# A change to a kernel

A Trainium2 kernel in Tile. Each change is traced through the code before it is run; then its result is given, and at the end why.

## The inputs

From the reference program:

~~~python
D_MODEL = 1024
BATCH = 1
SEQ = 1024
DEPTH = 2
CONV_WIDTH_MIX = D_MODEL // 2
CONV_GROUPS = 8
CONV_K = 3
DIFF_HEADS = 4
DIFF_HEAD_DIM = 64
DIFF_WIDTH = DIFF_HEADS * 2 * DIFF_HEAD_DIM
IN_WIDTH = 3 * CONV_WIDTH_MIX + 3 * DIFF_WIDTH
SPLITS = [CONV_WIDTH_MIX, 2 * CONV_WIDTH_MIX, 3 * CONV_WIDTH_MIX,
          3 * CONV_WIDTH_MIX + DIFF_WIDTH, 3 * CONV_WIDTH_MIX + 2 * DIFF_WIDTH]
Q_BLOCK = 128
ROPE_THETA = 10000.0
SUBLN_EPS = 1e-5
RWKV_HEAD = 64
RWKV_HEADS = D_MODEL // RWKV_HEAD
LORA_DECAY = 64
LORA_AAA = 64
LORA_MV = 32
LORA_GATE = 160
GN_EPS = 64e-5
D_FF = 2816
FFN_CONV_K = 3
DN_ALPHA = (2 * DEPTH) ** 0.25
DN_BETA = (8 * DEPTH) ** -0.25
LN_EPS = 1e-5
N_EVEN = (DEPTH + 1) // 2
N_ODD = DEPTH // 2
kernel_name = 'hybrid_shortconv_diffattn_rwkv7_deepnorm'
~~~

The reference program's inputs, by name, type and shape:

~~~text
x: float32 [1, 1024, 1024]
ev_w_in: float32 [1, 1024, 3072]
ev_conv_w: float32 [1, 3, 512]
ev_lam_q1: float32 [1, 64]
ev_lam_k1: float32 [1, 64]
ev_lam_q2: float32 [1, 64]
ev_lam_k2: float32 [1, 64]
ev_subln_g: float32 [1, 128]
ev_w_out: float32 [1, 1024, 1024]
rw_mix: float32 [1, 6, 1024]
rw_w_r: float32 [1, 1024, 1024]
rw_w_k: float32 [1, 1024, 1024]
rw_w_v: float32 [1, 1024, 1024]
rw_w_o: float32 [1, 1024, 1024]
rw_w0: float32 [1, 1024]
rw_w1: float32 [1, 1024, 64]
rw_w2: float32 [1, 64, 1024]
rw_a0: float32 [1, 1024]
rw_a1: float32 [1, 1024, 64]
rw_a2: float32 [1, 64, 1024]
rw_g1: float32 [1, 1024, 160]
rw_g2: float32 [1, 160, 1024]
rw_k_k: float32 [1, 1024]
rw_k_a: float32 [1, 1024]
rw_r_k: float32 [1, 16, 64]
rw_gn_g: float32 [1, 1024]
rw_gn_b: float32 [1, 1024]
rw_v0: float32 [0, 1024]
rw_v1: float32 [0, 1024, 32]
rw_v2: float32 [0, 32, 1024]
ffn_w_up: float32 [2, 1024, 5632]
ffn_conv_w: float32 [2, 3, 5632]
ffn_conv_b: float32 [2, 5632]
ffn_w_down: float32 [2, 2816, 1024]
ln1_g: float32 [2, 1024]
ln1_b: float32 [2, 1024]
ln2_g: float32 [2, 1024]
ln2_b: float32 [2, 1024]
~~~

## The kernel

This version passes the check below. Parts that the changes do not touch are left out, as marked.

~~~python
import itertools
import math
from contextlib import ExitStack
import numpy as np
import concourse.bass as bass
import concourse.tile as tile
from concourse import mybir
from concourse._compat import with_exitstack
F32 = mybir.dt.float32
F32R = mybir.dt.float32r
AF = mybir.ActivationFunctionType
ALU = mybir.AluOpType
AX = mybir.AxisListType
P = 128
T = 1024
D = 1024
KT = D // P
FF = 2816
NC = FF // P
ALPHA = 4.0 ** 0.25
LN_EPS = 1e-5
GN_EPS = 64e-5
SUB_EPS = 1e-5
LAM_INIT = 0.8 - 0.6 * math.exp(-0.0)
DECAY_C = math.exp(-0.5)
NEG = -1.0e30
AHEAD = 1500
FILL0 = (1, 1, 1, 1, 2, 2, 2, 2)
LOADS = (2, 0, 0, 6)
OPS = (1, 2, 2, 2, 0, 2, 2, 3)
FILL2 = (1, 1, 1, 1, 2, 2, 2, 2)
FILL3 = (3, 2, 1, 0, 0, 0, 0, 0)
_cols = {}
_n = 0
for _name, _w in (
    ("conv", 12), ("subg", 1),
    ("f0w", 132), ("f0b", 44), ("f1w", 132), ("f1b", 44),
    ("mix", 48), ("w0", 8), ("a0", 8), ("kk", 8), ("ka", 8), ("rk", 8), ("gng", 8), ("gnb", 8),
    ("l0g", 8), ("l0b", 8), ("l1g", 8), ("l1b", 8), ("l2g", 8), ("l2b", 8),
):
    _cols[_name] = (_n, _w)
    _n += _w
NPAR = _n
class Kern:
    def __init__(self, ctx, tc, ins, out):
        self.ctx, self.tc, self.nc = ctx, tc, tc.nc
        self.ins, self.out = ins, out
        nc = self.nc
        self.uid = 0
        self.pu = ctx.enter_context(tc.tile_pool(name="pu", bufs=40))
        self.pw = ctx.enter_context(tc.tile_pool(name="pw", bufs=6))
        self.pr = ctx.enter_context(tc.tile_pool(name="pr", bufs=2))
        self.ph = ctx.enter_context(tc.tile_pool(name="ph", bufs=2))
        self.ps = ctx.enter_context(tc.tile_pool(name="ps", bufs=4))
        self.pc = ctx.enter_context(tc.tile_pool(name="pc", bufs=1))
        self.pA = ctx.enter_context(tc.tile_pool(name="pA", bufs=2, space=bass.MemoryType.PSUM))
        self.pB = ctx.enter_context(tc.tile_pool(name="pB", bufs=4, space=bass.MemoryType.PSUM))
        self.pd = ctx.enter_context(tc.tile_pool(name="pd", bufs=1, space=bass.MemoryType.DRAM))
        self.par = self.pc.tile([P, NPAR], F32, name="par")
        self.ident = self.pc.tile([P, P], F32, name="ident")
        self.mhalf = self.pc.tile([P, 16], F32, name="mhalf")
        nc.vector.memset(self.mhalf, -0.5)
    def nm(self, s):
        self.uid += 1
        return f"{s}_{self.uid}"
    def U(self, s="u", dt=F32, shape=(P, 1024)):
        return self.pu.tile(list(shape), dt, tag="u", name=self.nm(s))
    def W(self, s="w", dt=F32R):
        return self.pw.tile([P, 1024], dt, tag="w", name=self.nm(s))
    def RAW(self, s="raw"):
        return self.pr.tile([P, 1024], F32, tag="raw", name=self.nm(s))
    def H(self, s="h"):
        return self.ph.tile([P, 512], F32, tag="h", name=self.nm(s))
    def S(self, w, s="s", tag=None, bufs=None):
        kw = {"bufs": bufs} if bufs else {}
        return self.ps.tile([P, w], F32, tag=tag or f"s{w}", name=self.nm(s), **kw)
    def A(self, s="psA"):
        return self.pA.tile([P, 1024], F32, tag="A", name=self.nm(s))
    def B(self, s="psB"):
        return self.pB.tile([P, 512], F32, tag="B", name=self.nm(s))
    def pc_(self, name, i=0):
        o, w = _cols[name]
        return self.par[:, o + i:o + i + 1]
    def split(self, raw, hi, lo):
        self.nc.scalar.copy(hi, raw)
        self.nc.vector.tensor_sub(lo, raw, hi.bitcast(F32))
    def load_split(self, src, alloc, s="w"):
        raw = self.RAW()
        self.nc.sync.dma_start(raw, src)
        hi, lo = alloc(s + "h", F32R), alloc(s + "l", F32R)
        self.split(raw, hi, lo)
        return hi, lo
    def load_split2(self, src, alloc, s="w", eng=None):
        raw = self.U(s + "r")
        self.nc.sync.dma_start(raw, src)
        hi, lo = alloc(s + "h", F32R), alloc(s + "l", F32R)
        if eng is None:
            self.nc.scalar.copy(hi, raw)
        else:
            eng.tensor_copy(hi, raw)
        self.nc.vector.tensor_sub(lo, raw, hi.bitcast(F32))
        return hi, lo
    def mm3(self, ps, ah, al, bh, bl, first, last):
        nc = self.nc
        nc.tensor.matmul(ps, ah, bh, start=first, stop=False)
        nc.tensor.matmul(ps, ah, bl, start=False, stop=False)
        nc.tensor.matmul(ps, al, bh, start=False, stop=last)
    def split_half(self, src, s="x"):
        t = self.U(s, F32R)
        self.nc.scalar.copy(t[:, :512], src)
        self.nc.vector.tensor_sub(t[:, 512:], src, t[:, :512].bitcast(F32))
        return t
    def col_tile(self, ps, wh, wl, xs, h):
        for kt in range(KT):
            ks = slice(kt * P, kt * P + P)
            x = xs[h][kt]
            self.mm3(ps, wh[:, ks], wl[:, ks], x[:, :512], x[:, 512:], kt == 0, kt == KT - 1)
    def ln_stats(self, r):
        nc = self.nc
        st = self.S(12, "bst")
        for j in range(2):
            nc.vector.bn_stats(st[:, j * 6:j * 6 + 6], r[:, j * 512:j * 512 + 512])
        mv = self.S(2, "mv")
        nc.vector.bn_aggr(mv, st)
        rs = self.S(1, "rstd")
        nc.gpsimd.tensor_scalar(rs, mv[:, 1:2], 1.0, LN_EPS, ALU.mult, ALU.add)
        nc.gpsimd.tensor_tensor(rs, rs, self.mhalf[:, 0:1], op=ALU.pow)
        return mv, rs
    def ln_norm(self, r):
        mv, rs = self.ln_stats(r)
        self.nc.vector.tensor_scalar(r, r, mv[:, 0:1], rs, ALU.subtract, ALU.mult)
        return r
    def bc_row(self, src_row, scale=None):
        t = self.U("bc")
        self.nc.sync.dma_start(t, src_row.broadcast_to([P, D]))
        if scale is not None:
            self.nc.gpsimd.tensor_scalar(t, t, scale, 0.0, ALU.mult, ALU.add)
        return t
    def ln_affine(self, dst, z, gbc, bbc, eng):
        eng.tensor_tensor(dst, z, gbc, op=ALU.mult)
        eng.tensor_tensor(dst, dst, bbc, op=ALU.add)
    def to_channels(self, zs, half, gname, bname, xs=None, xf=None):
        nc = self.nc
        hs = slice(half * 512, half * 512 + 512)
        for kt in range(KT):
# ... lines 146 to 224 left out
        ws = []
        for kt in range(KT):
# ... lines 227 to 242 left out
    def mixer0(self, then):
        nc, ins = self.nc, self.ins
        win = ins["win"]
        load_w = lambda ct: self.load_split(win[ct], self.W, "wi")
        first = [self.load_split2(win[12 + 4 * which], self.W, "wi") for which in range(2)]
        xs = [[], []]
        for kt in range(KT):
# ... lines 250 to 258 left out
        mneg = self.pc.tile([P, P], F32, tag="sq", name="mneg")
        ones = self.pc.tile([P, 1], F32, name="ones")
# ... lines 261 to 264 left out
        subg = self.pc.tile([P, 1], F32, name="subg")
        nc.gpsimd.tensor_scalar(subg, self.pc_("subg"), 1.0 - LAM_INIT, 0.0, ALU.mult, ALU.add)
        lam = self.pc.tile([P, 4], F32, name="lam")
        def make_lam():
            lamt = self.H("lam")
            lamv = lamt[:, 0:256].rearrange("p (a b) -> p a b", b=64)
            nc.sync.dma_start(lamv, ins["lam"].broadcast_to([P, 4, 64]))
            lp = lamt[:, 256:384].rearrange("p (a b) -> p a b", b=64)
            nc.vector.tensor_mul(lp[:, 0, :], lamv[:, 0, :], lamv[:, 1, :])
            nc.vector.tensor_mul(lp[:, 1, :], lamv[:, 2, :], lamv[:, 3, :])
            nc.vector.tensor_reduce(lam[:, 0:2], lp, axis=AX.X, op=ALU.add)
            nc.scalar.activation(lam[:, 0:2], lam[:, 0:2], AF.Exp)
            nc.vector.tensor_sub(lam[:, 2:3], lam[:, 0:1], lam[:, 1:2])
            nc.vector.tensor_scalar(lam[:, 3:4], lam[:, 2:3], 1.0, LAM_INIT, ALU.mult, ALU.add)
        qk, vt = {}, {}
        yb = [None] * 4
        yS = [self.pd.tile([P, T], F32, name=f"yS{i}") for i in range(KT - 1)]
        def proj_half(w, h):
            ps = self.B("pj")
            self.col_tile(ps, w[0], w[1], xs, h)
            return ps
        def evac_qk(f, ps, h, which):
            nc.scalar.activation(f[:, h * 512:h * 512 + 512], ps, AF.Copy, scale=0.125 if which == 0 else 1.0)
        def rope(hd, which, f):
            rot = self.U("qr")
            for b in range(2):
                nc.sync.dma_start(rot[b * 64:b * 64 + 32, :], f[b * 64 + 32:b * 64 + 64, :])
                nc.sync.dma_start(rot[b * 64 + 32:b * 64 + 64, :], f[b * 64:b * 64 + 32, :])
            nc.vector.tensor_mul(f, f, cosT)
            nc.vector.tensor_mul(rot, rot, sinT)
            nc.vector.tensor_add(f, f, rot)
            hi, lo = self.U("qh", F32R), self.U("ql", F32R)
            self.split(f, hi, lo)
            qk[hd, which] = (hi, lo)
        def qk_unit(hd, which):
            w = load_w(12 + which * 4 + hd)
            f = self.U("qf")
            for h in range(2):
                evac_qk(f, proj_half(w, h), h, which)
                if h == 1:
                    rope(hd, which, f)
                yield
# ... lines 307 to 346 left out
        def scores(hd, i):
            L = (i + 1) * P
# ... lines 349 to 400 left out
        def norm_stats(hd, ts):
            sq = self.U("sq")
            v = slice(ts[0] * P, ts[-1] * P + P)
            nc.scalar.activation(sq[:, v], yb[hd][:, v], AF.Square)
            ps = self.B("ss")
            for t in ts:
                nc.tensor.matmul(ps[:, t:t + 1], sq[:, t * P:t * P + P], ones, start=True, stop=True)
            rs = self.S(8, "rs")
            v = slice(ts[0], ts[-1] + 1)
            nc.vector.tensor_scalar(rs[:, v], ps[:, v], 1.0 / P, SUB_EPS, ALU.mult, ALU.add)
            nc.gpsimd.tensor_tensor(rs[:, v], rs[:, v], self.mhalf[:, v], op=ALU.pow)
            return rs
        def norm_apply(hd, ts, rs):
            n = len(ts)
            for h in range(0, n, 4):
                m = min(4, n - h)
                ps = self.B("rb")
                for j in range(m):
                    t = ts[h + j]
                    nc.tensor.transpose(ps[:, j * P:j * P + P], rs[:, t:t + 1].broadcast_to([P, P]), self.ident)
                v = yb[hd][:, ts[h] * P:(ts[h] + m) * P]
                nc.vector.scalar_tensor_tensor(v, v, subg, ps[:, :m * P], ALU.mult, ALU.mult)
        ys = [{}, {}]
        y3 = []
        def operands(h):
            for kt in (0, 1, 2, 4, 5, 6, 3):
                f = self.RAW("yf")
                nc.sync.dma_start(f[:, :512], yS[kt][:, h * 512:h * 512 + 512])
                ys[h][kt] = self.split_half(f[:, :512], "y")
                yield
        def operand3(ts):
            if not y3:
                y3.extend(self.U("y3", F32R) for _ in range(2))
            v = slice(ts[0] * P, ts[-1] * P + P)
            self.split(yb[3][:, v], y3[0][:, v], y3[1][:, v])
        def get(kt, t):
            if kt == KT - 1:
                return tuple(y[:, t * P:t * P + P] for y in y3)
            y, o = ys[t // 4][kt], (t % 4) * P
            return y[:, o:o + P], y[:, 512 + o:512 + o + P]
        def drain(gen, n=1000):
            for _ in range(n):
                if next(gen, self) is self:
                    return
        def seq(*gens):
            for g in gens:
                yield from g
# ... lines 448 to 450 left out
        pss = [[self.B("pj") for _ in range(2)] for _ in range(2)]
        for kt in range(KT):
            ks = slice(kt * P, kt * P + P)
            for h in range(2):
                x = xs[h][kt]
                for which in range(2):
                    wh, wl = first[which]
                    self.mm3(pss[which][h], wh[:, ks], wl[:, ks], x[:, :512], x[:, 512:], kt == 0, kt == KT - 1)
        for which in range(2):
            for h in range(2):
                evac_qk(fs[which], pss[which][h], h, which)
        for which in range(2):
            drain(unit, 1)
# ... lines 464 to 466 left out
        after = then(get)
# ... lines 468 to 471 left out
        def follow(hd, i, p):
# ... lines 473 to 476 left out
            values(hd, qp)
            ts = [2 * qp, 2 * qp + 1] if hd == 3 else list(range(8)) if qp == 3 else None
            if ts:
                rs = norm_stats(hd, ts)
                def apply():
                    norm_apply(hd, ts, rs)
                    if hd == 3:
                        operand3(ts)
                    else:
                        nc.sync.dma_start(yS[4 + hd], yb[hd])
                late.append(apply)
        plan = [FILL0] * 2 + [FILL2, FILL3]
        for hd in range(4):
            for i in range(8):
# ... lines 491 to 498 left out
                if hd == 3:
                    drain(after, LOADS[i] if i < 4 else 4)
                    drain(ops, OPS[i])
        follow(*prev)
# ... lines 503 to 506 left out
    def rwkv(self, xf, then):
        nc, ins = self.nc, self.ins
# ... lines 509 to 511 left out
        der = pc.tile([P, 80], F32, name="der")
        nc.vector.tensor_scalar(der[:, 0:48], par[:, mixo:mixo + 48], -1.0, 1.0, ALU.mult, ALU.add)
        for i, n in enumerate(("w0", "a0", "ka")):
            o = _cols[n][0]
            nc.vector.tensor_scalar(der[:, 48 + 8 * i:56 + 8 * i], par[:, o:o + 8], 0.5, 0.0, ALU.mult, ALU.add)
        nc.vector.tensor_scalar(der[:, 72:80], der[:, 64:72], -1.0, 1.0, ALU.mult, ALU.add)
        onem = lambda i: der[:, i:i + 1]
        hw0, ha0, hka, omk = (lambda c: der[:, 48 + c:49 + c]), (lambda c: der[:, 56 + c:57 + c]), (lambda c: der[:, 64 + c:65 + c]), (lambda c: der[:, 72 + c:73 + c])
        ind = pc.tile([P, 2], F32, name="ind")
        nc.sync.dma_start(ind, ins["ind"])
        blk = pc.tile([P, P], F32, tag="sq", name="blk")
        nc.sync.dma_start(blk, ins["blk"])
        msk = pc.tile([P, P], F32, name="msk")
        nc.sync.dma_start(msk, ins["msk"])
        gc = pc.tile([P, 2, 2, 2, 16], F32, name="gc")
        gateS = [pd.tile([4, P, T], F32, name=f"gateS{i}") for i in range(2)]
        rTS = [pd.tile([P, T], F32, name=f"rTS{i}") for i in range(8)]
        boS = [pd.tile([P, T], F32, name=f"boS{i}") for i in range(8)]
        xfS = [pd.tile([P, T], F32, name=f"xfS{i}") for i in range(8)]
        for kt in range(KT):
            nc.sync.dma_start(xfS[kt], xf[kt])
        bvS = [pd.tile([4, P, T], F32, name=f"bvS{i}") for i in range(2)]
        vS = [pd.tile([8, P, 512], F32, name=f"vS{i}") for i in range(2)]
        aS, rS = ([pd.tile([4, P, T], F32, name=f"{n}S{i}") for i in range(2)] for n in "ar")
        bkS = [pd.tile([4, P, 2 * T], F32, name=f"bkS{i}") for i in range(2)]
        def variant(i, kt, x=None, h=None, eng=None):
            xm = self.U("xm")
            x = xf[kt] if x is None else x
            o, n = (0, T) if h is None else (h * 512, 512)
            nc.scalar.activation(xm[:, :n], x[:, o:o + n], AF.Identity, scale=onem(i * 8 + kt))
            f = 0 if o else 1
            (eng or nc.vector).scalar_tensor_tensor(xm[:, f:n], x[:, o + f - 1:o + n - 1], self.pc_("mix", i * 8 + kt), xm[:, f:n], ALU.mult, ALU.add)
            return xm
        def ahead(items, make, n=2):
            made = []
            for j in range(len(items) + n):
                if j < len(items):
                    made.append(make(items[j]))
                if j >= n:
                    yield items[j - n], made[j - n]
        def split2(src):
            t = self.U("xv", F32R)
            nc.vector.tensor_copy(t[:, :512], src)
            nc.vector.tensor_sub(t[:, 512:], src, t[:, :512].bitcast(F32))
            return t
        def spread(i, src=None):
            xs = [[], []]
            def make(kt):
                x = None
                if src is not None:
                    x = self.U("xf")
                    nc.sync.dma_start(x, src[kt])
                return variant(i, kt, x)
            for kt, xm in ahead(range(KT), make):
                for h in range(2):
                    xs[h].append(split2(xm[:, h * 512:h * 512 + 512]))
                yield
            return xs
        def lora1(steps):
            lws, pss = {}, {}
            for i, js in steps:
                for j in js:
                    lws[j] = self.W("lw", F32)
                    nc.sync.dma_start(lws[j], ins["lo1"][j])
                    pss[j] = [self.B("lo") for _ in range(2)]
            yield
            for kt, xms in ahead(range(KT), lambda kt: [variant(i, kt) for i, _ in steps]):
                for (i, js), xm in zip(steps, xms):
                    for j in js:
                        for h in range(2):
                            nc.tensor.matmul(pss[j][h], lws[j][:, kt * P:kt * P + P], xm[:, h * 512:h * 512 + 512], start=kt == 0, stop=kt == KT - 1)
                yield
            return pss
        hid = self.U("hidlo", F32R)
        whi, ahi = self.U("whi", F32R), self.U("ahi", F32R)
        gfS = [pd.tile([P, T], F32, name=f"gfS{i}") for i in range(2)]
        def loras():
            pss = yield from lora1([(5, (2, 3))])
            for j in (2, 3):
                g = self.U("gf")
                for h in range(2):
                    nc.scalar.activation(g[:, h * 512:h * 512 + 512], pss[j][h], AF.Tanh, scale=0.5)
                nc.vector.tensor_scalar(g, g, 0.5, 0.5, ALU.mult, ALU.add)
                nc.sync.dma_start(gfS[j - 2], g)
            yield
            pss = yield from lora1([(1, (0,)), (4, (1,))])
            th = self.U("th")
            for h in range(2):
                hs = slice(h * 512, h * 512 + 512)
                nc.scalar.activation(th[:, hs], pss[0][h], AF.Tanh)
                nc.scalar.copy(ahi[:, hs], pss[1][h])
                nc.vector.tensor_sub(hid[64:128, hs], pss[1][h][64:128, :], ahi[64:128, hs].bitcast(F32))
            nc.vector.tensor_copy(whi, th)
            nc.vector.tensor_sub(hid[0:64, :], th[0:64, :], whi[0:64, :].bitcast(F32))
        def project(xs, w, evac, by_half=False):
            load = lambda ct: self.load_split(w[ct], self.W, "wp")
            ws = [load(0), load(1)]
            if not isinstance(xs, list):
                xs = drain(xs)
            pss = [self.A("pr") for _ in range(2)]
            steps = [(kt, h) for kt in range(KT) for h in range(2)]
            if by_half:
                steps = [(kt, h) for h in range(2) for kt in range(KT)]
            for n, (kt, h) in enumerate(steps):
                ks = slice(kt * P, kt * P + P)
                x = xs[h][kt]
                for (wh, wl), ps in zip(ws, pss):
                    self.mm3(ps[:, h * 512:h * 512 + 512], wh[:, ks], wl[:, ks], x[:, :512], x[:, 512:], kt == 0, kt == KT - 1)
                if n in (5, 11):
                    yield
            nxt = load(2)
            for ct in range(2):
                evac(ct, pss[ct])
                yield
            for ct in range(2, 8):
                wh, wl = nxt
                ps = self.A("pr")
                for h in range(2):
                    self.col_tile(ps[:, h * 512:h * 512 + 512], wh, wl, xs, h)
                    if h == 0:
                        if ct < 7:
                            nxt = load(ct + 1)
                        yield
                evac(ct, ps)
                yield
        def drain(gen, n=1000):
            for _ in range(n):
                try:
                    next(gen)
                except StopIteration as e:
                    return e.value
        def r_evac(ct, ps):
            f = self.U("rT")
            nc.scalar.copy(f, ps)
            nc.sync.dma_start(rTS[ct], f)
        xs = [[], []]
        for h in range(2):
            for kt, xm in ahead(range(KT), lambda kt: variant(0, kt, h=h)):
                xs[h].append(split2(xm[:, :512]))
        lo = loras()
        kops = spread(2)
        for j, _ in enumerate(project(xs, ins["wr"], r_evac, True)):
            drain(lo, 2)
            if j == 14:
                drain(kops, 2)
        drain(lo)
        def gates():
            gah, gal = self.load_split2(gfS[0], self.U, "ga")
            raw, tmp, gst = self.U("gf2"), self.U("gtmp", F32R), self.U("gst", F32R)
            nc.sync.dma_start(raw, gfS[1])
            nc.vector.tensor_copy(tmp, raw)
            nc.vector.tensor_copy(gst, raw)
            nc.vector.tensor_sub(gst[32:64, :], raw[32:64, :], tmp[32:64, :].bitcast(F32))
            yield
            w2a = self.load_split2(ins["lo2"][2], self.U, "g2")
            raw, w2b, tmp = self.U("g2r"), self.U("g2b", F32R), self.U("g2t", F32R)
            nc.sync.dma_start(raw, ins["lo2"][3])
            nc.scalar.copy(tmp, raw)
            nc.scalar.copy(w2b[0:64, :], raw[0:64, :])
            nc.vector.tensor_sub(w2b[64:96, :], raw[64:96, :], tmp[64:96, :].bitcast(F32))
            yield
            for ct in range(8):
                cs = slice(ct * P, ct * P + P)
                ps = self.A("gt")
                for h in range(2):
                    hs = slice(h * 512, h * 512 + 512)
                    nc.tensor.matmul(ps[:, hs], w2a[0][:, cs], gah[:, hs], start=True, stop=False)
                    nc.tensor.matmul(ps[:, hs], w2a[0][:, cs], gal[:, hs], start=False, stop=False)
                    nc.tensor.matmul(ps[:, hs], w2a[1][:, cs], gah[:, hs], start=False, stop=False)
                    nc.tensor.matmul(ps[:, hs], w2b[0:96, cs], gst[0:96, hs], start=False, stop=True)
                g = self.U("gate")
                nc.scalar.copy(g, ps)
                nc.sync.dma_start(gateS[ct // 4][ct % 4], g)
                yield
        def lora2_w(j, lo_first):
            raw = self.RAW()
            nc.sync.dma_start(raw, ins["lo2"][j])
            st, tmp = self.U("l2s", F32R), self.U("l2t", F32R)
            hi, lo = (slice(64, 128), slice(0, 64)) if lo_first else (slice(0, 64), slice(64, 128))
            nc.scalar.copy(tmp, raw)
            nc.scalar.copy(st[hi, :], raw[hi, :])
            nc.vector.tensor_sub(st[lo, :], raw[lo, :], tmp[lo, :].bitcast(F32))
            return st
        w2s = lora2_w(0, False)
        a2s = lora2_w(1, True)
        cmask = self.U("cmask")
        nc.sync.dma_start(cmask, ins["cmask"].broadcast_to([P, T]))
        ch = lambda ap: ap.rearrange("p (c s) -> p c s", s=64)
        ch2 = lambda ap: ap.rearrange("p (c a s) -> p c a s", a=2, s=64)
        half = lambda h: slice(h * 64, h * 64 + 64)
        def lora2(st, rows, hi, cs):
            pss = []
            for h in range(2):
                hs = slice(h * 512, h * 512 + 512)
                ps = self.B("l2")
                nc.tensor.matmul(ps, st[:, cs], hi[:, hs], start=True, stop=False)
                nc.tensor.matmul(ps, st[rows, cs], hid[rows, hs], start=False, stop=True)
                pss.append(ps)
            return pss
        def k_evac(ct, psk):
            cs = slice(ct * P, ct * P + P)
            kk, sq, kp = self.U("kk"), self.U("sq"), self.U("kp")
            nc.scalar.activation(kk, psk, AF.Identity, scale=self.pc_("kk", ct))
            nc.scalar.activation(sq, kk, AF.Square)
            psa = lora2(a2s, slice(64, 128), ahi, cs)
            ta = self.U("ta")
            for h in range(2):
                nc.scalar.activation(ta[:, h * 512:h * 512 + 512], psa[h], AF.Tanh, scale=0.5, bias=ha0(ct))
            nc.scalar.activation(kp, ta, AF.Identity, scale=hka(ct), bias=omk(ct))
            nc.vector.tensor_mul(kp, kp, psk)
            psw = lora2(w2s, slice(0, 64), whi, cs)
            e1 = self.U("e1")
            e2 = self.U("e2")
            for h in range(2):
                nc.scalar.activation(e1[:, h * 512:h * 512 + 512], psw[h], AF.Tanh, scale=0.5, bias=hw0(ct))
            nc.gpsimd.tensor_scalar(e1, e1, 0.5, 0.5, ALU.mult, ALU.add)
            nc.vector.tensor_tensor_scan(e2, cmask, e1, 0.0, ALU.mult, ALU.add)
            nc.scalar.activation(e1, e2, AF.Exp, scale=-DECAY_C)
            nc.scalar.activation(e2, e2, AF.Exp, scale=DECAY_C)
            for hd in range(2):
                nc.scalar.copy(gc[half(ct % 4 // 2), ct // 4, ct % 2, hd, :], ch(e1)[hd * 64:hd * 64 + 64, :, 63])
            yield
            pss = self.B("ss")
            for t in range(8):
                nc.tensor.matmul(pss[:, 2 * t:2 * t + 2], sq[:, t * P:t * P + P], ind, start=True, stop=True)
            rs = self.S(16, "krs")
            nc.vector.tensor_scalar(rs, pss[:, :16], 1e-24, None, ALU.max)
            nc.gpsimd.tensor_tensor(rs, rs, self.mhalf, op=ALU.pow)
            nc.gpsimd.tensor_scalar(sq.rearrange("p (h o) -> p h o", o=64), rs.rearrange("p (h o) -> p h o", o=1).broadcast_to([P, 16, 64]), 1.0, 0.0, ALU.mult, ALU.add)
            yield
            for h in range(2):
                pt = self.B("kb")
                for j in range(4):
                    t = h * 4 + j
                    nc.tensor.transpose(pt[:, j * P:j * P + P], sq[:, t * P:t * P + P], self.ident)
                hs = slice(h * 512, h * 512 + 512)
                nc.vector.tensor_mul(kk[:, hs], kk[:, hs], pt)
            rT = self.U("rT")
            nc.sync.dma_start(rT, rTS[ct])
            g, j = ct // 4, ct % 4
            nc.vector.scalar_tensor_tensor(ta, ta, 1.0, kk, ALU.add, ALU.mult)
            for h in range(2):
                bk = self.U("bk")
                hs = slice(h * 512, h * 512 + 512)
                bv_ = ch2(bk)
                fb = j // 2
                nc.vector.scalar_tensor_tensor(bv_[:, :, fb, :], ch(ta[:, hs]), 0.5, ch(e2[:, hs]), ALU.mult, ALU.mult)
                nc.gpsimd.tensor_tensor(bv_[:, :, 1 - fb, :], ch(kp[:, hs]), ch(e2[:, hs]), op=ALU.mult)
                nc.sync.dma_start(bkS[g][j, :, h * 1024:h * 1024 + 1024], bk)
            nc.vector.scalar_tensor_tensor(ch(kk)[:, :, 1:], ch(kk)[:, :, 1:], -1.0, ch(e1)[:, :, :63], ALU.mult, ALU.mult)
            nc.vector.tensor_scalar(ch(kk)[:, :, 0], ch(kk)[:, :, 0], -1.0, None, ALU.mult)
            nc.sync.dma_start(aS[g][j], kk)
            nc.vector.scalar_tensor_tensor(kp, kp, self.pc_("rk", ct), rT, ALU.mult, ALU.mult)
            nc.sync.dma_start(boS[ct], kp)
            nc.gpsimd.tensor_tensor(rT, rT, e1, op=ALU.mult)
            nc.sync.dma_start(rS[g][j], rT)
        parts, xv = [], []
        def k_step(ct, psk):
            if ct == 7:
                xv.append(drain(spread(3, xfS)))
            if parts:
                drain(parts[-1])
            parts.append(k_evac(ct, psk))
            drain(parts[-1], 1)
        for j, _ in enumerate(project(kops, ins["wk"], k_step)):
            if j % 2 == 0 and j > 3:
                drain(parts[-1], 1)
        drain(parts[-1])
        bvs = {}
        def load_bv(ct):
            bvs[ct] = self.U("bv")
            nc.sync.dma_start(bvs[ct], boS[ct])
        def v_evac(ct, ps):
            if ct == 0:
                load_bv(0)
            f = self.U("vT")
            nc.scalar.copy(f, ps)
            bv = bvs[ct]
            if ct < 7:
                load_bv(ct + 1)
            o = self.U("vtok")
            for h in range(2):
                hs = slice(h * 512, h * 512 + 512)
# ... lines 795 to 799 left out
            for h in range(2):
                hs = slice(h * 512, h * 512 + 512)
                pt = self.B("bo")
                nc.tensor.matmul(pt, blk, bv[:, hs], start=True, stop=True)
                nc.vector.tensor_mul(bv[:, hs], f[:, hs], pt)
            nc.sync.dma_start(bvS[ct // 4][ct % 4], bv)
        ST = pc.tile([P, 2, 256], F32, name="ST")
        nc.gpsimd.memset(ST, 0.0)
        YS = [[pd.tile([P, 1024], F32, name=f"YS{q}_{i}") for i in range(2)] for q in range(4)]
        mbc = [msk[:, j * 64:j * 64 + 64].rearrange("p (o b t) -> p o b t", o=1, b=1).broadcast_to([P, 2, 4, 64]) for j in range(2)]
        Z = [self.W("z", F32) for _ in range(2)]
# ... lines 811 to 813 left out
        def chunk_operands(q, g, s, a):
            bk, z = self.W("bk", F32), Z[turn[0]]
            turn[0] = 1 - turn[0]
            nc.sync.dma_start(bk.rearrange("p (i c) -> p i c", i=2), bkS[g][2 * s:2 * s + 2, :, q * 512:q * 512 + 512].rearrange("i p c -> p i c"))
            zv = z.rearrange("p (i h c) -> p i h c", i=2, h=2)
            for hd in range(2):
                nc.sync.dma_start(zv[half(hd), :, hd, :], (aS, rS)[a][g][2 * s:2 * s + 2, half(hd), q * 256:q * 256 + 256].rearrange("i p c -> p i c"))
            return bk, z.rearrange("p (i h c t) -> p i h c t", i=2, h=2, t=64)
        def chunk_products(bk, zv, i):
            ps = self.B("am")
            for c in range(4):
                nc.tensor.matmul(ps[:, c * P:c * P + P].rearrange("p (h t) -> p h t", h=2), bk[:, i * 512 + c * P:i * 512 + c * P + P], zv[:, i, :, c, :], start=True, stop=True)
            return ps.rearrange("p (c h t) -> p h c t", c=4, h=2)
        def prepare1(q, g, u):
            XS = []
            tD = pd.tile([2, 32, 32, 32], F32, name=self.nm("tD"))
            for s in range(2):
                xs = self.U("xs")
                bk, zv = chunk_operands(q, g, s, 0)
                for i in range(2):
                    pv = chunk_products(bk, zv, i)
                    nc.vector.tensor_mul(xs[:, i * 512:i * 512 + 512].rearrange("p (h c t) -> p h c t", h=2, t=64), pv, mbc[0])
                    if i == 1:
                        xv = xs.rearrange("p (h t) -> p h t", t=64)
                        for b in range(2):
                            nc.sync.dma_start(tD[b, s * 16:s * 16 + 16].rearrange("h s t -> s h t"), xv[s * 64 + b * 32:s * 64 + b * 32 + 32, :, b * 32:b * 32 + 32])
                    yield
                XS.append(xs)
            u["XS"] = XS
            G = self.U("G")
# ... lines 844 to 847 left out
            R = self.W("R", F32)
# ... lines 849 to 863 left out
            tT = pd.tile([2, 32, 16, 2, 32], F32, name=self.nm("tT"))
            tU = pd.tile([32, 32, 32], F32, name=self.nm("tU"))
# ... lines 866 to 870 left out
        def prepare3(q, g, u):
            AR, BKT = [], []
# ... lines 873 to 888 left out
        def prepare2(q, g, u):
            XS, tT, tU = u["XS"], u["tT"], u["tU"]
            TT = self.U("TT")
# ... lines 892 to 919 left out
            XV = []
            RB = self.U("rb")
            for s in range(2):
                pairs = lambda S: S[g][2 * s:2 * s + 2, :, q * 256:q * 256 + 256].rearrange("i (h p) t -> p (i h) t", h=2)
                nc.sync.dma_start(XS[s][half(s), :].rearrange("p (n t) -> p n t", n=4), pairs(aS))
                xv = self.U("xv")
                nc.sync.dma_start(xv[half(1 - s), :].rearrange("p (c v) -> p c v", c=4),
                                  vS[g][2 * q:2 * q + 2, :, s * 256:s * 256 + 256].rearrange("t (a s) v -> s (t a) v", a=2))
                nc.sync.dma_start(RB[half(s), :].rearrange("p (n t) -> p n t", n=4), pairs(rS))
                XV.append(xv)
            u["XV"], u["RB"] = XV, RB
            yield
        hot = lambda: self.tc.high_priority(AHEAD)
        heads = [(n, s, half(s), ((n // 2) * 8 + (n % 2) * 4) * 64, (n // 2) * 512 + (n % 2) * 64) for n in range(4) for s in range(2)]
        def chunks(work, pump):
            ps_ = self.A("sq")
            po_ = self.B("po")
            at = []
            for w, (i, c) in enumerate(work):
                (q, g), u = units[i], U_[i]
                if c == 0:
                    u["O"] = self.U("O")
                    for s in range(2):
                        nc.scalar.copy(u["XV"][s][half(s), 0:256], ST[half(s), g, :])
                at.append((q, g, u, c, ps_[:, w * 512:w * 512 + 512], po_[:, w * 256:w * 256 + 256]))
            xss = []
            with hot():
                for q, g, u, c, ps, po in at:
                    for n, s, F, o, _ in heads:
                        nc.tensor.matmul(ps[F, n * 64:n * 64 + 64], u["XS"][s][:, o + c * 64:o + c * 64 + 64], u["XV"][s][:, c * 256 + n * 64:c * 256 + n * 64 + 64], start=True, stop=True)
                    xs = self.S(256, "xs")
                    nc.scalar.copy(xs, ps[:, 0:256])
                    xss.append(xs)
            for w, (q, g, u, c, ps, po) in enumerate(at):
                for n, s, F, _, _ in heads:
                    nc.tensor.matmul(po[F, n * 64:n * 64 + 64], u["RB"][F, n * 256 + c * 64:n * 256 + c * 64 + 64], u["XV"][s][F, c * 256 + n * 64:c * 256 + n * 64 + 64], start=w == 0 and n == 0, stop=False)
            pump()
            with hot():
                for (q, g, u, c, ps, po), xs in zip(at, xss):
                    for n, s, F, o, _ in heads:
                        nc.tensor.matmul(ps[F, 256 + n * 64:320 + n * 64], u["TT"][F, o + c * 64:o + c * 64 + 64], xs[F, n * 64:n * 64 + 64], start=True, stop=True)
                    for s in range(2):
                        nc.scalar.copy(u["XV"][s][half(s), c * 256:c * 256 + 256], ps[half(s), 256:512])
            pump()
            with hot():
                for q, g, u, c, ps, po in at:
                    if q == 3 and c == 3:
                        continue
                    for n, s, F, _, o in heads:
                        nc.tensor.matmul(ps[F, n * 64:n * 64 + 64], u["BKT"][s][:, o + c * P:o + c * P + 64], u["XV"][s][:, c * 256 + n * 64:c * 256 + n * 64 + 64], start=True, stop=True)
                    sm = self.S(256, "sm")
                    nc.vector.tensor_add(sm, ps[:, 0:256], ST[:, g, :])
                    gv = lambda F: gc[F, g, :, :, 4 * q + c:4 * q + c + 1].rearrange("p a h o -> p (a h) o").broadcast_to([F.stop - F.start, 4, 64])
                    v4 = lambda ap: ap.rearrange("p (n v) -> p n v", v=64)
                    if c < 3:
                        for s in range(2):
                            F = half(s)
                            nc.vector.tensor_tensor(v4(u["XV"][s][F, c * 256 + 256:c * 256 + 512]), v4(sm[F, :]), gv(F), op=ALU.mult)
                    eng = nc.gpsimd if c < 3 else nc.vector
                    eng.tensor_tensor(v4(ST[:, g, :]), v4(sm), gv(slice(0, P)), op=ALU.mult)
            pump()
            for w, (q, g, u, c, ps, po) in enumerate(at):
                for n, s, F, o, _ in heads:
                    nc.tensor.matmul(po[F, n * 64:n * 64 + 64], u["AR"][s][:, o + c * 64:o + c * 64 + 64], u["XV"][s][:, c * 256 + n * 64:c * 256 + n * 64 + 64], start=False, stop=w == len(at) - 1 and n == 3)
            for q, g, u, c, ps, po in at:
                nc.scalar.copy(u["O"][:, c * 256:c * 256 + 256], po)
            pump()
        def finish(q, g, O):
# ... lines 988 to 990 left out
            nc.vector.tensor_scalar(mu, mu, 1.0 / 64, None, ALU.mult)
            bc = lambda t: t.rearrange("p (h o) -> p h o", o=1).broadcast_to([P, 16, 64])
            nc.vector.tensor_tensor(Ov, Ov, bc(mu), op=ALU.subtract)
            yield
            Y = self.W("Y", F32)
            nc.scalar.activation(Y, O, AF.Square)
            vr = self.S(16, "gvr")
            nc.vector.tensor_reduce(vr, Y.rearrange("p (h v) -> p h v", v=64), axis=AX.X, op=ALU.add)
# ... lines 999 to 1001 left out
            bv, gt = self.RAW("bv"), self.RAW("gt")
            for t, src in ((bv, bvS), (gt, gateS)):
                nc.gpsimd.dma_start(t.rearrange("p (i t) -> p i t", i=4), src[g][:, :, q * 256:q * 256 + 256].rearrange("i p t -> p i t"))
            yield
            for i in range(2):
# ... lines 1007 to 1009 left out
                for s in range(2):
                    pr = 2 * s + i
                    kt = 4 * g + pr
                    nc.scalar.activation(Y[:, pr * 256:pr * 256 + 256].rearrange("p (c t) -> p c t", t=64), pt.rearrange("p (c s t) -> p c s t", s=2, t=64)[:, :, s, :],
                                         AF.Identity, scale=self.pc_("gng", kt), bias=self.pc_("gnb", kt))
                yield
            eng = nc.vector if q == 3 else nc.gpsimd
            eng.tensor_tensor(Y, Y, bv, op=ALU.add)
            eng.tensor_tensor(Y, Y, gt, op=ALU.mult)
            nc.gpsimd.dma_start(YS[q][g], Y)
            yield
        units = [(q, g) for q in range(4) for g in range(2)]
        n_u = len(units)
        U_ = [{} for _ in range(n_u)]
        none = iter(())
        p1, p2, p3 = ((lambda i, f=f: f(*units[i], U_[i]) if i < n_u else none) for f in (prepare1, prepare2, prepare3))
        def chain(*gens):
            for gen in gens:
                yield from gen
        pre = chain(p1(0), p1(1), p3(0), p2(0), p1(2))
        vgen = project(xv[0], ins["wv"], v_evac)
        gen = gates()
        for ct in range(8):
            drain(vgen, 1)
            if ct in (5, 6):
                drain(gen, 1)
            drain(pre, 2)
            drain(vgen, 1)
            drain(pre, 2)
        drain(vgen)
        drain(pre)
        hl = {}
        def take(q, g):
            if (q, g) not in hl:
                hl[q, g] = self.load_split2(YS[q][g], self.U, "yh")
            return hl[q, g]
        def get(kt, t):
            h, l = take(t // 2, kt // 4)
            o = (kt % 4) * 256 + (t % 2) * P
            return h[:, o:o + P], l[:, o:o + P]
        after = then(get)
        tail = none
        steps = {(6, 1): 1, (6, 3): 1, (6, 5): 1, (6, 9): 2, (7, 0): 1, (7, 1): 1, (7, 2): 1}
        steps.update({(7, p): 1 for p in range(6, 10)})
        steps.update({(8, p): 1 + p % 2 for p in range(10)})
        early = {(7, 4): 0, (8, 0): 1, (8, 5): 2}
        for i in range(n_u + 1):
# ... lines 1057 to 1073 left out
            for h in range(2):
                chunks(([(i - 1, 2 + h)] if i else []) + ([(i, h)] if i < n_u else []), pump)
            drain(tl)
            drain(g2)
            drain(g3)
            drain(g1)
            tail = finish(*units[i - 1], U_[i - 1]["O"]) if i else none
        for _ in range(5):
            drain(tail, 1)
# ... lines 1083 to 1085 left out
def build(tc, ins, out, stop=None):
    with ExitStack() as ctx:
        k = Kern(ctx, tc, ins, out)
        nc = k.nc
        def res_tail(alpha, tail):
            def f(t, r, dh, ps):
                ds_ = slice(dh * 512, dh * 512 + 512)
                nc.vector.scalar_tensor_tensor(r[:, ds_], r[:, ds_], alpha, ps, ALU.mult, ALU.add)
                if dh == 1:
                    tail(t, r)
            return f
        r0 = {}
        x = ins["x"]
        def first_out(get):
            tail, res = k.make_tail("l0g", "l0b", (ins["lng"][0:1, :], ins["lnb"][0:1, :]), "hl")
            yield from k.out_proj(ins["wout"], get, [x[t * P:t * P + P, :] for t in range(8)], res_tail(ALPHA, tail))
            r0.update(res)
# ... lines 1103 to 1112 left out
        r1["spill"] = [k.pd.tile([P, D], F32, name=f"resS{t}") for t in range(8)]
        k.ffn(0, r0["xs"], r0["acc"], tail)
        r2 = {}
        def mix_out(get):
            tail, res = k.make_tail("l2g", "l2b", (ins["lng"][2:3, :], ins["lnb"][2:3, :]), "hl")
            yield from k.out_proj(ins["wo"], get, r1["spill"], res_tail(1.0, tail), in_w=(3, 4), eng=nc.vector)
            r2.update(res)
# ... lines 1120 to 1124 left out
        tail, _ = k.make_tail(None, None, (ins["lng"][3:4, :], ins["lnb"][3:4, :]), "out")
        k.ffn(1, r2["xs"], r2["acc"], tail)
def pack(inputs):
# ... lines 1128 to 1130 left out
    o["x"] = np.ascontiguousarray(x)
    o["xT"] = np.ascontiguousarray(x.T).reshape(KT, P, T)
    def cols(w):
        n = w.shape[1] // P
        return np.ascontiguousarray(w.reshape(KT, P, n, P).transpose(2, 1, 0, 3)).reshape(n, P, KT * P)
    o["win"] = cols(f["ev_w_in"][0])
    o["wout"] = np.ascontiguousarray(f["ev_w_out"][0]).reshape(KT, P, D)
    o["wup"] = np.stack([cols(f["ffn_w_up"][l]) for l in range(2)])
    o["wdn"] = np.ascontiguousarray(f["ffn_w_down"]).reshape(2, NC, P, D)
    for n, s in (("wr", "rw_w_r"), ("wk", "rw_w_k"), ("wv", "rw_w_v")):
        o[n] = cols(f[s][0])
    o["wo"] = np.ascontiguousarray(f["rw_w_o"][0]).reshape(KT, P, D)
    def lo1(w, reps):
        w = np.concatenate([w] * reps, axis=1)
        w = np.concatenate([w, w[:, :P - w.shape[1]]], axis=1) if w.shape[1] < P else w
        return np.ascontiguousarray(w.reshape(KT, P, P).transpose(1, 0, 2)).reshape(P, KT * P)
# ... lines 1147 to 1151 left out
    def put(name, a):
        a = np.asarray(a).reshape(-1, P).T
        c, w = _cols[name]
        assert a.shape[1] == w, (name, a.shape)
        par[:, c:c + w] = a
# ... lines 1157 to 1188 left out
def kernel(**inputs):
    import concourse.bacc as bacc
    from concourse.bass_utils import run_bass_kernel_spmd
    arrays = pack(inputs)
    nc = bacc.Bacc("TRN2", target_bir_lowering=False, num_devices=1)
    ins = {n: nc.dram_tensor(n, a.shape, mybir.dt.from_np(a.dtype), kind="ExternalInput").ap() for n, a in arrays.items()}
    out = nc.dram_tensor("out", (T, D), F32, kind="ExternalOutput").ap()
    with tile.TileContext(nc, schedule_with_timeline_sim=True) as tc:
        build(tc, ins, out)
    r = run_bass_kernel_spmd(nc, [arrays], core_ids=[0])
    return r.results[0]["out"].reshape(1, T, D)
~~~

## The check

Each version is built for the chip and then run in the instruction-level simulator with its race detector on. The run must end, and the outputs must be finite and agree with the reference within bounds. A version can fail by a data race, a semaphore race, a deadlock, NaN or inf, wrong values, a read of memory that it has not written, or a refusal by the build. The simulator fills memory that was never written with NaN and refuses most reads of bytes that still belong to an earlier tile. Tile gives a tile its slot at its first write; tiles of one tag take their slots in the order in which the code first writes them, while other ready work may be reordered; a deadlock over slots is found when the kernel is built.

## Change 1, to the kernel above

~~~diff
--- before.py
+++ after.py
@@ -25,6 +25,7 @@
 DECAY_C = math.exp(-0.5)
 NEG = -1.0e30
 AHEAD = 1500
+LEAD = 2
 FILL0 = (1, 1, 1, 1, 2, 2, 2, 2)
 LOADS = (2, 0, 0, 6)
 OPS = (1, 2, 2, 2, 0, 2, 2, 3)
@@ -554,8 +555,7 @@
             nc.vector.tensor_copy(t[:, :512], src)
             nc.vector.tensor_sub(t[:, 512:], src, t[:, :512].bitcast(F32))
             return t
-        def spread(i, src=None):
-            xs = [[], []]
+        def spread(xs, i, src=None):
             def make(kt):
                 x = None
                 if src is not None:
@@ -566,7 +566,6 @@
                 for h in range(2):
                     xs[h].append(split2(xm[:, h * 512:h * 512 + 512]))
                 yield
-            return xs
         def lora1(steps):
             lws, pss = {}, {}
             for i, js in steps:
@@ -603,37 +602,52 @@
                 nc.vector.tensor_sub(hid[64:128, hs], pss[1][h][64:128, :], ahi[64:128, hs].bitcast(F32))
             nc.vector.tensor_copy(whi, th)
             nc.vector.tensor_sub(hid[0:64, :], th[0:64, :], whi[0:64, :].bitcast(F32))
-        def project(xs, w, evac, by_half=False):
-            load = lambda ct: self.load_split(w[ct], self.W, "wp")
-            ws = [load(0), load(1)]
-            if not isinstance(xs, list):
-                xs = drain(xs)
+        def load_w(w, ct):
+            return self.load_split(w[ct], self.W, "wp")
+        def project(xs, w, evac, by_half=False, ws=None, pair=True):
+            ws = ws or [load_w(w, ct) for ct in range(2)]
+            def step(ps, w, kt, h):
+                ks = slice(kt * P, kt * P + P)
+                x = xs[h][kt]
+                self.mm3(ps[:, h * 512:h * 512 + 512], w[0][:, ks], w[1][:, ks], x[:, :512], x[:, 512:], kt == 0, kt == KT - 1)
             pss = [self.A("pr") for _ in range(2)]
             steps = [(kt, h) for kt in range(KT) for h in range(2)]
             if by_half:
                 steps = [(kt, h) for h in range(2) for kt in range(KT)]
             for n, (kt, h) in enumerate(steps):
-                ks = slice(kt * P, kt * P + P)
-                x = xs[h][kt]
-                for (wh, wl), ps in zip(ws, pss):
-                    self.mm3(ps[:, h * 512:h * 512 + 512], wh[:, ks], wl[:, ks], x[:, :512], x[:, 512:], kt == 0, kt == KT - 1)
+                for wt, ps in zip(ws, pss):
+                    step(ps, wt, kt, h)
                 if n in (5, 11):
-                    yield
-            nxt = load(2)
+                    yield n // 6, "m"
+            nxt = load_w(w, 2)
             for ct in range(2):
                 evac(ct, pss[ct])
-                yield
-            for ct in range(2, 8):
-                wh, wl = nxt
+                yield ct, "e"
+            for ct in range(2, 6 if pair else 8):
+                wt = nxt
                 ps = self.A("pr")
                 for h in range(2):
-                    self.col_tile(ps[:, h * 512:h * 512 + 512], wh, wl, xs, h)
+                    for kt in range(KT):
+                        step(ps, wt, kt, h)
                     if h == 0:
                         if ct < 7:
-                            nxt = load(ct + 1)
-                        yield
+                            nxt = load_w(w, ct + 1)
+                        yield ct, "m"
                 evac(ct, ps)
-                yield
+                yield ct, "e"
+            if pair:
+                ws = [nxt, load_w(w, 7)]
+                pss = [self.A("pr") for _ in range(2)]
+                for n in range(KT + LEAD):
+                    for ps, wt, kt in zip(pss, ws, (n, n - LEAD)):
+                        if 0 <= kt < KT:
+                            for h in range(2):
+                                step(ps, wt, kt, h)
+                    if n == KT - 1:
+                        evac(6, pss[0])
+                    yield n, "t"
+                evac(7, pss[1])
+                yield 7, "e"
         def drain(gen, n=1000):
             for _ in range(n):
                 try:
@@ -649,12 +663,20 @@
             for kt, xm in ahead(range(KT), lambda kt: variant(0, kt, h=h)):
                 xs[h].append(split2(xm[:, :512]))
         lo = loras()
-        kops = spread(2)
-        for j, _ in enumerate(project(xs, ins["wr"], r_evac, True)):
-            drain(lo, 2)
-            if j == 14:
+        xk = [[], []]
+        kops = spread(xk, 2)
+        wks = []
+        for ct, at in project(xs, ins["wr"], r_evac, True):
+            if at != "t":
+                drain(lo, 2)
+            if (ct, at) == (5, "m"):
                 drain(kops, 2)
+            if at == "t" and ct >= LEAD:
+                drain(kops, 1)
+            if at == "t" and ct in (1, KT - 2):
+                wks.append(load_w(ins["wk"], len(wks)))
         drain(lo)
+        drain(kops)
         def gates():
             gah, gal = self.load_split2(gfS[0], self.U, "ga")
             raw, tmp, gst = self.U("gf2"), self.U("gtmp", F32R), self.U("gst", F32R)
@@ -696,6 +718,7 @@
         a2s = lora2_w(1, True)
         cmask = self.U("cmask")
         nc.sync.dma_start(cmask, ins["cmask"].broadcast_to([P, T]))
+        xv, wvs, parts = [[], []], [], {}
         ch = lambda ap: ap.rearrange("p (c s) -> p c s", s=64)
         ch2 = lambda ap: ap.rearrange("p (c a s) -> p c a s", a=2, s=64)
         half = lambda h: slice(h * 64, h * 64 + 64)
@@ -710,21 +733,23 @@
             return pss
         def k_evac(ct, psk):
             cs = slice(ct * P, ct * P + P)
-            kk, sq, kp = self.U("kk"), self.U("sq"), self.U("kp")
-            nc.scalar.activation(kk, psk, AF.Identity, scale=self.pc_("kk", ct))
-            nc.scalar.activation(sq, kk, AF.Square)
+            kp = self.U("kp")
             psa = lora2(a2s, slice(64, 128), ahi, cs)
             ta = self.U("ta")
             for h in range(2):
                 nc.scalar.activation(ta[:, h * 512:h * 512 + 512], psa[h], AF.Tanh, scale=0.5, bias=ha0(ct))
             nc.scalar.activation(kp, ta, AF.Identity, scale=hka(ct), bias=omk(ct))
-            nc.vector.tensor_mul(kp, kp, psk)
             psw = lora2(w2s, slice(0, 64), whi, cs)
             e1 = self.U("e1")
-            e2 = self.U("e2")
             for h in range(2):
                 nc.scalar.activation(e1[:, h * 512:h * 512 + 512], psw[h], AF.Tanh, scale=0.5, bias=hw0(ct))
             nc.gpsimd.tensor_scalar(e1, e1, 0.5, 0.5, ALU.mult, ALU.add)
+            yield
+            psk = psk[0]
+            kk, sq, e2 = self.U("kk"), self.U("sq"), self.U("e2")
+            nc.scalar.activation(kk, psk, AF.Identity, scale=self.pc_("kk", ct))
+            nc.vector.tensor_mul(kp, kp, psk)
+            nc.scalar.activation(sq, kk, AF.Square)
             nc.vector.tensor_tensor_scan(e2, cmask, e1, 0.0, ALU.mult, ALU.add)
             nc.scalar.activation(e1, e2, AF.Exp, scale=-DECAY_C)
             nc.scalar.activation(e2, e2, AF.Exp, scale=DECAY_C)
@@ -765,18 +790,32 @@
             nc.sync.dma_start(boS[ct], kp)
             nc.gpsimd.tensor_tensor(rT, rT, e1, op=ALU.mult)
             nc.sync.dma_start(rS[g][j], rT)
-        parts, xv = [], []
+        def k_pre(ct):
+            psk = []
+            parts[ct] = (psk, k_evac(ct, psk))
+            drain(parts[ct][1], 1)
         def k_step(ct, psk):
-            if ct == 7:
-                xv.append(drain(spread(3, xfS)))
-            if parts:
-                drain(parts[-1])
-            parts.append(k_evac(ct, psk))
-            drain(parts[-1], 1)
-        for j, _ in enumerate(project(kops, ins["wk"], k_step)):
-            if j % 2 == 0 and j > 3:
-                drain(parts[-1], 1)
-        drain(parts[-1])
+            parts[ct][0].append(psk)
+            drain(parts[ct][1], 1)
+            if ct and ct != 6:
+                drain(parts[ct - 1][1])
+        vops = spread(xv, 3, xfS)
+        for ct, at in project(xk, ins["wk"], k_step, ws=wks):
+            if at == "m":
+                k_pre(ct)
+                if ct > 1:
+                    drain(parts[ct - 1][1], 1)
+            if at == "t":
+                if ct == 0:
+                    drain(parts[5][1], 1)
+                if ct == 2:
+                    drain(parts[5][1])
+                if ct in (3, 5):
+                    k_pre((ct + 9) // 2)
+                if ct >= LEAD:
+                    drain(vops, 1)
+                if ct in (1, KT - 2):
+                    wvs.append(load_w(ins["wv"], len(wvs)))
         bvs = {}
         def load_bv(ct):
             bvs[ct] = self.U("bv")
@@ -1026,8 +1065,9 @@
         def chain(*gens):
             for gen in gens:
                 yield from gen
+        drain(vops)
         pre = chain(p1(0), p1(1), p3(0), p2(0), p1(2))
-        vgen = project(xv[0], ins["wv"], v_evac)
+        vgen = project(xv, ins["wv"], v_evac, ws=wvs, pair=False)
         gen = gates()
         for ct in range(8):
             drain(vgen, 1)
~~~

### Trace

1. The hunks in order.
   - `LEAD = 2` is a new constant.
   - `spread(xs, i, src)` fills lists passed to it (tag "u", through `split2`).
   - `project` takes `ws` and `pair`, yields (index, kind), and can run column tiles 6 and 7 skewed over two tiles of tag "A" with four of tag "w".
   - The r loop drives `lo` and `kops` by kind and preloads `wks`.
   - `xv`, `wvs` and `parts` move up, and `parts` becomes a dict.
   - `k_evac` gets an extra yield, with psk read only after it.
   - `k_pre`, a new `k_step` and a new k loop replace the old ones; the closing `drain(parts[-1])` goes. `vops` and `wvs` are added.
   - `drain(vops)` is added before `pre`, and `vgen` uses `pair=False`.

2. Do the pair-mode matmuls cover every kt once? `zip(pss, ws, (n, n - LEAD))` over n = 0..9: tile 6 has kt = n for n = 0..7; tile 7 has kt = n-2 for n = 2..9. At n=0, kt=-2 is excluded; at n=5 they are 5 and 3; at n=9, tile 6 has kt=9, excluded, and tile 7 has kt=7. Each half starts at kt 0 with `start` and stops at kt 7. Each half is 512 fp32, one 2 KiB bank, so the two open groups in an A tile are in separate banks, and the Trainium skill's PSUM page limits a start flag's clearing to the output's own bank. Covered exactly.

3. Does `evac(6, pss[0])` come after the last matmul of tile 6? It runs at n = 7, after `step(ps, wt, 7, h)` for both halves. `evac(7, ...)` follows the loop, after n = 9. The two A slots are taken from tiles 4 and 5; tile 5 was handed to `evac(5)` before. In the k loop that runs stage two, which contains all reads of psk. The slots can be freed.

4. Do the six "w" slots jam in the r tail? Tiles 6 and 7 hold hi and lo each: 4. At t = 1 the first `load_w` of wk takes 2, making 6. At t = 6 the second asks for 2 more and waits for tile 6's weights, last read by the matmuls of n = 7. Those matmuls need neither the new weights nor anything after them, so the wait ends. `wks` has 2 entries at the end, and `wvs` follows the same t = 1 and t = 6 pattern.

5. Is `lo` finished before its results are used? In the r loop the non-"t" yields are 2 + 2 + 4·2 = 12, so up to 24 advances. `loras` has 9 + 1 + 9 = 19 yields; it ends in time, and `drain(lo)` stands behind it. `kops`: 2 advances at (5, "m"), one at each t = 2..9, so 10, more than its 8 yields; `drain(kops)` also follows. `xk` has 8 entries per half before the wk projection.

6. Are the tag "u" slots a problem? In the r tail, tile 7 releases two xs tiles at each n ≥ 2, and `kops` advances just then, writing two split tiles. In the k tail `vops` advances in the same rhythm. The total cannot be formed, since the owner of `xf` lies in left-out lines (`make_tail`, `build`). No cycle shows in the printed lines: xs releases depend on matmuls with operands written earlier.

7. Is psk present when stage two reads it? `k_pre(ct)` makes an empty list and advances to the first yield; `k_step` appends and then advances, and `psk = psk[0]` runs afterwards. `k_pre` calls: (0,"m"), (1,"m") at n = 5 and 11 of the first pair, (2..5,"m"), then t = 3 gives 12//2 = 6 and t = 5 gives 14//2 = 7. `evac(6)` comes at n = 7, after the yields t = 3 and t = 5. All parts exist in time.

8. How far is each part driven? `k_evac` has three yields: after the pre part, after the gc copies, after the krs work. The final stretch has the transposes, `bkS`, `aS`, `boS` and `rS` stores.
   - Part 0: `k_pre(0)` to yield 1, `k_step(0)` to yield 2, then `k_step(1)` finishes it with `drain(parts[ct - 1][1])`.
   - Part 1: `k_step(1)` to yield 2; (2,"m") drains one, to yield 3; `k_step(2)` finishes it.
   - Part 4 goes the same way: (5,"m") moves it on and `k_step(5)` finishes it.
   - Part 5: `k_step(5)` to yield 2; t = 0 to yield 3; t = 2 `drain(parts[5][1])` finishes it, and `ct != 6` skips it in `k_step(6)`.
   - Part 6: `k_step(6)` to yield 2; `k_step(7)` finishes it, as 7 - 1 = 6.
   - Part 7: `k_pre(7)` at t = 5 to yield 1; `k_step(7)` to yield 2.

9. Who finishes part 7? After `evac(7)`, `project` yields (7, "e"), and the k loop acts only on "m" and "t". Then it ends. The old code's closing line, `drain(parts[-1])`, is among the removed lines, and the next line is `bvs = {}`. The last hunk adds `drain(vops)`, not a drain of `parts[7][1]`. Lines left out are unchanged from the version where `parts` was a list of generators ended by the removed line, and the diff puts no call into them. So the generator of channel tile 7 stays at its second yield.

10. What remains unwritten? With ct = 7, g = 1 and j = 3: `bkS[1][3]`, `aS[1][3]`, `rS[1][3]` and all of `boS[7]`. The gc copy for ct 7 is before yield 2 and does happen.

11. Who reads these? `v_evac(6)` calls `load_bv(7)`, whose `nc.sync.dma_start(bvs[ct], boS[ct])` reads `boS[7]`, a separate DRAM tile with no writer at all. `prepare1(0, 1)`, in `pre` as `p1(1)`, calls `chunk_operands` with s = 1: `bkS[g][2 * s:2 * s + 2, ...]` takes rows 2 and 3, row 3 unwritten, and `aS` likewise. Nothing orders a later write in: there is none. Left untouched, the values would be NaN, and the read itself is of never-written memory.

12. `drain(vops)`: 8 advances at t = 2..9 plus this drain complete `xv` before `vgen` is first advanced, and `wvs` is complete. That place closes.

13. Forecast: the skewed projection, slots and preloads hold on the printed lines. The certain fault, independent of schedule, is the unfinished part 7, met as a read of `boS[7]` and of row 3 of `bkS[1]` and `aS[1]` that were never written. NaN farther on would be its consequence, so the uninitialised read ranks first.

Verdict before the run: it reads memory that it has not written, or goes out of bounds (chance of passing: 3 in 100).

### Result

The version produced NaN or inf.

~~~text
NonfiniteError: aS1_8686 has 16384 nan elements, 50%
~~~

## Trying a fix

Steps 9 to 11 found it: `parts[7][1]` stops at its second yield, before the `aS` store. The DMA for `g = 1`, `s = 1` reads 2 x 64 x 256 = 32768 elements of `aS1`; row 3, 16384 of them or 50%, is NaN. The loop's closing drain must return.

~~~diff
--- before.py
+++ after.py
@@ -817,4 +817,5 @@
                 if ct in (1, KT - 2):
                     wvs.append(load_w(ins["wv"], len(wvs)))
+        drain(parts[7][1])
         bvs = {}
         def load_bv(ct):
~~~

The drain issues the row 3 stores of `bkS[1]`, `aS[1]` and `rS[1]`, and `boS[7]`, before any code that reads them. Part 6 is already finished by `k_step(7)`. The resumed stretch adds `rT` and two `bk` tiles; with 16 split tiles, six operands of part 7 and six long-lived tiles this makes 31 of 40 "u" slots. A slot jam or a later fault that the NaN hid remains a small risk. Chance of passing: 90 in 100.

The patched version passed the check.

The pass confirms that finishing `parts[7]` is enough; the whole check ran, though the version was not run on a chip. It cures the fault. "The loop's closing drain must return" is too strong: for these reads any point in code order before `p1(1)` and `load_bv(7)` would do, such as after the first `drain(vgen, 1)`. The total of 31 slots rests partly on left-out lines and was not tested alone.

## Why change 1 failed

The deciding rule comes from the code: a suspended generator issues nothing past its last yield. The removed `drain(parts[-1])` protected the stores before the change. The check fills unwritten memory with NaN; a chip would be harmed too, since no instruction writes those rows and it would compute on leftover bytes (not run). Why the message names `aS1` before `bkS1`, read first in `chunk_operands`, is not settled.

The trace in hindsight. The forecast found the right fault, but its verdict named the wrong kind of failure: the result is NaN or inf, not a read of unwritten memory. Step 9 decided it, with step 8's yield count and step 11's readers.

Step 5 is false: "2 + 2 + 4·2 = 12, so up to 24 advances" leaves out the final `7, "e"`, so there are 13 non-"t" yields and up to 26 advances; its conclusion stands. Step 13's "NaN farther on" is false in place: the message finds the NaN in `aS1` itself, so its ranking of the uninitialised read ahead of NaN is false too. Step 1 lists `wvs` among the names that move up, but the diff adds it new; nothing later rests on that.

Step 6 rested partly on left-out lines; its slot doubt is eased by the patched version, which keeps the change's slot counts, adds the last stretch of part 7 and passes the check. The unwritten `boS[7]`, `bkS` and `rS` rows are the same fault, which the patched version lacks.

To carry over. When a change restages generators and removes a closing drain, count the yields and the advances of the last item, and confirm that its final stores run before their readers.
